# A change to a kernel

A Trainium2 kernel in Tile for eight cores. Each change is traced through the code before it is run; then its result is given, and at the end why.

## The inputs

From the reference program:

~~~python
D_MODEL = 2048
BATCH = 1
SEQ = 256
DEPTH = 1
D_MIX = D_MODEL
ATTN_HEADS = 8
HEAD_DIM = 128
D_ATTN = ATTN_HEADS * HEAD_DIM
SGU_GROUPS = 8
SGU_GROUP_DIM = (D_MIX - D_ATTN) // SGU_GROUPS
D_SGU = SGU_GROUPS * SGU_GROUP_DIM
D_IN = 3 * D_ATTN + 2 * D_SGU
MOBA_BLOCK = 256
MOBA_TOPK = 3
Q_CHUNK = 32
SGU_CHUNK = 128
D_FF = 5632
EPS = 1e-6
NEG_INF = -1e30
kernel_name = 'hymba_moba_sgu_macaron'
_drawn_inputs = setup_float32
def setup_float32(seed: int = 0) -> dict:
    key = jax.random.key(0)
    ks = jax.random.split(key, 20)
    n = lambda k, shape, s: jax.random.normal(k, shape, jnp.float32) * s
    gain = lambda k, shape: 1.0 + 0.05 * jax.random.normal(k, shape, jnp.float32)
    L = DEPTH
    return {
        'x': n(ks[0], (BATCH, SEQ, D_MODEL), 1.0),
        'ffn1_norm': gain(ks[1], (L, D_MODEL)),
        'ffn1_w_gate': n(ks[2], (L, D_MODEL, D_FF), D_MODEL ** -0.5),
        'ffn1_w_up': n(ks[3], (L, D_MODEL, D_FF), D_MODEL ** -0.5),
        'ffn1_w_down': n(ks[4], (L, D_FF, D_MODEL), D_FF ** -0.5),
        'mix_norm': gain(ks[5], (L, D_MODEL)),
        'w_in': n(ks[6], (L, D_MODEL, D_IN), D_MODEL ** -0.5),
        'q_norm': gain(ks[7], (L, HEAD_DIM)),
        'k_norm': gain(ks[8], (L, HEAD_DIM)),
        'sgu_ln_gain': gain(ks[9], (L, D_SGU)),
        'sgu_ln_bias': n(ks[10], (L, D_SGU), 0.02),
        'sgu_w_spatial': n(ks[11], (L, SGU_GROUPS, SGU_CHUNK, SGU_CHUNK), 0.5 * SGU_CHUNK ** -0.5),
        'sgu_b_spatial': 1.0 + 0.1 * jax.random.normal(ks[12], (L, SGU_GROUPS, SGU_CHUNK), jnp.float32),
        'attn_out_gain': gain(ks[13], (L, D_ATTN)),
        'sgu_out_gain': gain(ks[14], (L, D_SGU)),
        'w_out': n(ks[15], (L, D_MIX, D_MODEL), D_MIX ** -0.5),
        'ffn2_norm': gain(ks[16], (L, D_MODEL)),
        'ffn2_w_gate': n(ks[17], (L, D_MODEL, D_FF), D_MODEL ** -0.5),
        'ffn2_w_up': n(ks[18], (L, D_MODEL, D_FF), D_MODEL ** -0.5),
        'ffn2_w_down': n(ks[19], (L, D_FF, D_MODEL), D_FF ** -0.5),
    }
def setup_float32(seed=0):
    import zlib
    import numpy as np
    out = dict(_drawn_inputs(seed))
    spreads = {}
    factors = {'sgu_ln_gain': 7.062, 'sgu_ln_bias': 34.419, 'ffn2_norm': 3.972}
    for name, (base, spread) in spreads.items():
        noise = np.random.default_rng([zlib.crc32(name.encode()), seed]).standard_normal(out[name].shape)
        drawn = base * np.exp(spread * noise) if base else spread * noise
        out[name] = __import__('jax').numpy.asarray(drawn.astype(out[name].dtype))
    for name, factor in factors.items():
        out[name] = (out[name] * factor).astype(out[name].dtype)
    return out
def setup_inputs():
    return {k: jnp.asarray(v).astype(jnp.bfloat16) for k, v in setup_float32(0).items()}
~~~

## The kernel

This version passes the check below. Parts that the changes do not touch are left out, as marked.

~~~python
import contextlib
from concourse import bass, mybir
F32 = mybir.dt.float32
BF16 = mybir.dt.bfloat16
ACT = mybir.ActivationFunctionType
ALU = mybir.AluOpType
AX = mybir.AxisListType
SH = ("core_a", "core_b", "hbm")
EPS = 1e-6
NEG = -1e30
D = 2048
FS = 704
# ... lines 13 to 24 left out
def kernel(tc, ins, outs):
    nc = tc.nc
    out = outs[0]
    groups = [list(range(8))]
    v, s, g, t = nc.vector, nc.scalar, nc.gpsimd, nc.tensor
    with contextlib.ExitStack() as st:
        pool = st.enter_context(tc.sbuf_pool(name="const", bufs=1))
        wp = st.enter_context(tc.sbuf_pool(name="weights", bufs=1))
        work = st.enter_context(tc.sbuf_pool(name="work", bufs=2))
        sm = st.enter_context(tc.sbuf_pool(name="small", bufs=2))
        pb = st.enter_context(tc.psum_pool(name="pb", bufs=1))
        def bank(tag, shape=(128, 512)):
            return pb.tile(list(shape), F32, name=f"bk{tag}", tag=tag)
        ntb = [0]
        def tbank(tag=None):
            ntb[0] += 1
            return pb.tile([128, 4, 128], BF16, name="tb", tag=tag or ("T" if ntb[0] % 2 else "X"))
        E = mybir.EngineType
        st.enter_context(tc.manual_schedule(engines={E.PE, E.SP, E.Activation, E.DVE, E.Pool}))
        ident = pool.tile([128, 128], BF16, name="ident")
        v.memset(ident[:], 1.0)
        g.affine_select(out=ident[:], in_=ident[:], pattern=[[-1, 128]], compare_op=ALU.is_equal, fill=0.0, base=0, channel_multiplier=1)
        one = pool.tile([128, 512], BF16, name="one")
        v.memset(one[:], 1.0)
# ... lines 49 to 55 left out
        loads, hold = [], []
# ... lines 57 to 60 left out
        def ld(out_, in_, depth=DEPTH):
            d = nc.sync.dma_start(out=out_, in_=in_)
            while hold:
                data_dep(d, hold.pop())
            if len(loads) >= depth:
                data_dep(d, loads[-depth])
            loads.append(d)
        gu = [wp.tile([128, 2, FS], BF16, name=f"gu{k}") for k in range(16)]
        dn = [wp.tile([128, D], BF16, name=f"dn{k}") for k in range(6)]
        def load_gu(n, k):
            for j, u in enumerate(("gate", "up")):
                yield ld(gu[k][:, j], ins[f"{n}_w_{u}"][0, k * 128:(k + 1) * 128, :], 4 if n == "ffn2" and k < 3 else DEPTH)
        def load_dn(n, k, c):
            r = 128 if k < 5 else 64
            ld(dn[k][0:r, c * 1024:(c + 1) * 1024], ins[f"{n}_w_down"][0, k * 128:k * 128 + r, c * 1024:(c + 1) * 1024], 4)
        def load_ffn2():
            for k in range(16):
                yield from load_gu("ffn2", k)
            for c in range(2):
                for k in range(6):
                    yield load_dn("ffn2", k, c)
        ld(xs[0][0][:], xv[:, 0, 0])
        for k in range(16):
            list(load_gu("ffn1", k))
            if k in (1, 4, 8):
                for h in range(2):
                    ld(xs[h][(k + 2) // 3][:], xv[:, h, (k + 2) // 3])
        for k in range(6):
            for c in range(2):
                load_dn("ffn1", k, c)
        pid = nc.sync.partition_id()
        w1 = [wp.tile([128, 3, 4, 128], BF16, name=f"w1{k}") for k in range(4)]
        w2 = [wp.tile([128, 2, 4, 128], BF16, name=f"w2{k}") for k in range(4)]
        wiv = ins["w_in"][0].rearrange("(k p) (j c) -> p j k c", p=128, j=5)
        for k in range(4):
            for i, j in ((0, 0), (1, 1), (2, 4)):
                ld(w1[k][:, i], wiv[:, j, 4 * k:4 * k + 4, bass.ds(pid * 128, 128)], 4)
        for k in range(4):
            for i, j in ((0, 2), (1, 3)):
                ld(w2[k][:, i], wiv[:, j, 4 * k:4 * k + 4, bass.ds(pid * 128, 128)], 4)
        wo = [wp.tile([128, 4, 256], BF16, name=f"wo{i}") for i in range(4)]
        wov = ins["w_out"][0].rearrange("(k p) (j c) -> p j k c", p=128, j=2)
        def load_wo():
            for i in range(4):
                for j in range(2):
                    yield ld(wo[i][:, :, j * 128:(j + 1) * 128], wov[:, j, 4 * i:4 * i + 4, bass.ds(pid * 128, 128)], 4)
        aT = [[pool.tile([128, 2, 128], BF16, name=f"aT{h}{i}") for i in range(3)] for h in range(2)]
        for h in range(2):
            v.memset(aT[h][2][64:128, 1], 0.0)
        v.memset(dn[5][64:128, :], 0.0)
        mask = pool.tile([128, 256], BF16, name="mask")
        v.memset(mask[:], 0.0)
        g.affine_select(out=mask[:], in_=mask[:], pattern=[[-1, 256]], compare_op=ALU.is_ge, fill=NEG, base=128, channel_multiplier=1)
        dm = pool.tile([128, 1], F32, name="dm")
        def table(func, after):
            s.activation(out=dm[:], in_=after, func=func)
        table(ACT.Silu, mhalf[:, 0:1])
        pw = bank("X")
        for _ in range(8):
            t.matmul(pw[:], lhsT=one[:, 0:128], rhs=one[:], start=True, stop=True)
        c1 = pool.tile([128, 16], F32, name="c1")
        p = tbank()
        t.transpose(out=p[:, 0, 0:16], in_=vec1[:], identity=ident[0:16, 0:16])
        v.tensor_copy(out=c1[:], in_=p[:, 0, 0:16])
        xT = [[pool.tile([128, 4, 128], BF16, name=f"xT{h}{c}", tag=f"xT{h}{c}") for c in range(4)] for h in range(2)]
        def x_t(h, c):
            p = tbank()
            for i in range(4):
                t.transpose(out=p[:, i], in_=xs[h][c][:, i * 128:(i + 1) * 128], identity=ident[:])
            v.tensor_tensor(out=xT[h][c][:], in0=p[:], in1=c1[:, 4 * c:4 * c + 4].unsqueeze(2).broadcast_to([128, 4, 128]), op=ALU.mult)
        def rsq(out_, in_, eps=EPS):
            v.tensor_scalar(out=out_, in0=in_, scalar1=eps, scalar2=None, op0=ALU.add)
            g.tensor_tensor(out=out_, in0=out_, in1=mhalf[:, 0:out_.shape[1]], op=ALU.pow)
        rs = {}
        xms = [pool.tile([128, 4], F32, name=f"xms{h}") for h in range(2)]
        def x_sq(h, c):
            junk = work.tile([128, 512], BF16, name="junk")
            s.activation(out=junk[:], in_=xs[h][c][:], func=ACT.Square, scale=D ** -0.5, accum_out=xms[h][:, c:c + 1])
        def x_stat(h):
            ms = sm.tile([128, 1], F32, name="ms")
            v.tensor_reduce(out=ms[:], in_=xms[h][:], axis=AX.X, op=ALU.add)
            rs[h] = sm.tile([128, 1], F32, name="rs0")
# ... lines 143 to 152 stand in the diff
            nsem[0] += 1
            inc = cc.remote_dma_broadcast_einops(dst, src, remote_sem=sem, **kw)
            cc.wait_inc(sem, inc, acquire=[dst])
        def a2a(dst, src):
            xch(dst[:], src[:], rearrange="R p S f -> S p R f")
        def ag(dst, src):
            xch(dst[:], src[:], repeat="R p f -> S p R f")
        def take(it, n):
            last = None
            for _ in range(n):
                e = next(it, it)
                if e is it:
                    break
                last = e
            return last
        def gu_steps(h, lhs, banks):
            for k in range(16):
                for (c0, c1_), b in zip(CH, banks):
                    n = c1_ - c0
                    t.matmul(b[:, 0:2 * n], lhsT=lhs(k), rhs=gu[k][:, :, c0:c1_], start=(k == 0), stop=(k == 15))
                    yield
        def act_pre(h, banks, r):
            a = work.tile([128, FS], BF16, name="a")
            act = work.tile([128, FS], BF16, name="act")
            for (c0, c1_), b in zip(CH, banks):
                n = c1_ - c0
                s.activation(out=a[:, c0:c1_], in_=b[:, 0:n], func=ACT.Silu, scale=r[:])
                v.scalar_tensor_tensor(out=act[:, c0:c1_], in0=b[:, n:2 * n], scalar=r[:], in1=a[:, c0:c1_], op0=ALU.mult, op1=ALU.mult)
            return a, act
        def act_tr(h, act, tag=None):
            for i, (c0, c1_) in enumerate(CH):
                p = tbank(tag)
                t.transpose(out=p[:, 0], in_=act[:, c0:c0 + 128], identity=ident[:])
                m = c1_ - c0 - 128
                t.transpose(out=p[0:m, 1], in_=act[:, c0 + 128:c1_], identity=ident[:])
                if i == 0:
                    s.copy(out=aT[h][0][:], in_=p[:, 0:2])
                elif i == 1:
                    v.tensor_copy(out=aT[h][1][:], in_=p[:, 0:2])
                else:
# ... lines 193 to 238 stand in the diff
        kT = [pool.tile([128, 128], BF16, name=f"kT{h}") for h in range(2)]
        vv = [pool.tile([128, 2, 128], BF16, name=f"vv{h}") for h in range(2)]
# ... lines 241 to 247 stand in the diff
        CG = 0.044715
        KG = (2 / 3.141592653589793) ** 0.5
        class Mix:
            def __init__(self, h, bs, bg, bo):
                self.h, self.n = h, h + 1
                self.bs, self.bo, self.bg = bs, bo, bg
                self.snd = work.tile([128, 260], BF16, name="msnd")
                self.nst = sm.tile([128, 2], F32, name="mst")
                self.jk = work.tile([128, 128], BF16, name="jk")
            def stat(self):
                h = self.h
                self.r, ms = gathered_rs(ag1[h], "rsm")
                self.em = sm.tile([128, 2], F32, name="em")
                for i, e in enumerate((EPS, 4 * EPS)):
                    v.tensor_scalar(out=self.em[:, i:i + 1], in0=ms[:], scalar1=EPS, scalar2=e, op0=ALU.add, op1=ALU.mult)
                self.rg = sm.tile([128, 1], F32, name="rg")
                v.tensor_scalar(out=self.rg[:], in0=self.r[:], scalar1=CG * KG, scalar2=None, op0=ALU.mult)
            def mask(self):
                n = self.n
                self.ps = bank(self.bs, (128, 256))
                t.matmul(self.ps[:, 0:128 * n], lhsT=ident[:], rhs=mask[:, 256 - 128 * n:256], start=True, stop=False)
            def qk(self, p, pg):
                self.pg = pg
                fs = []
                for j, nm in ((1, "fk"), (0, "fqr")):
                    ms2 = sm.tile([128, 1], F32, name="m" + nm)
                    s.activation(out=self.jk[:], in_=p[:, j], func=ACT.Square, scale=128 ** -0.5, accum_out=ms2[:])
                    f = sm.tile([128, 1], F32, name=nm)
                    v.tensor_scalar(out=f[:], in0=ms2[:], scalar1=self.em[:, 0:1], scalar2=None, op0=ALU.add)
                    g.tensor_tensor(out=f[:], in0=f[:], in1=mhalf[:, 0:1], op=ALU.pow)
                    fs.append(f)
                self.q = work.tile([128, 128], BF16, name="q")
                self.k = work.tile([128, 128], BF16, name="k")
                s.copy(out=self.q[:], in_=p[:, 0])
                v.tensor_scalar(out=self.k[:], in0=p[:, 1], scalar1=fs[0][:], scalar2=None, op0=ALU.mult)
                self.fr = fs[1]
            def fqs(self):
                self.fq = sm.tile([128, 2], F32, name="fq")
                for i, e in enumerate((128 ** -0.5, -(128 ** -0.5))):
                    v.tensor_scalar(out=self.fq[:, i:i + 1], in0=self.fr[:], scalar1=e, scalar2=None, op0=ALU.mult)
            def tq(self):
                self.pq = tbank("T")
                t.transpose(out=self.pq[:, 0], in_=self.q[:], identity=ident[:])
# ... lines 291 to 297 stand in the diff
                n, ps = self.n, self.ps
                for j in range(n):
                    t.matmul(ps[:, j * 128:(j + 1) * 128], lhsT=self.qT[:], rhs=kT[j][:], start=False, stop=(j == n - 1))
            def smax(self):
                n, ps = self.n, self.ps
                mx = sm.tile([128, 1], F32, name="mx")
                v.tensor_reduce(out=mx[:], in_=ps[:, 0:128 * n], axis=AX.X, op=ALU.max)
                self.nm = sm.tile([128, 1], F32, name="nm")
                v.tensor_tensor(out=self.nm[:], in0=mx[:], in1=self.fq[:, 1:2], op=ALU.mult)
            def sexp(self):
                n, ps = self.n, self.ps
                self.pe = work.tile([128, 256], BF16, name="pe")
                self.sx = sm.tile([128, 1], F32, name="sumx")
                s.activation(out=self.pe[:, 0:128 * n], in_=ps[:, 0:128 * n], func=ACT.Exp, scale=self.fq[:, 0:1], bias=self.nm[:], accum_out=self.sx[:])
            def norm(self):
                n, sx = self.n, self.sx
                ri = sm.tile([128, 1], F32, name="ri")
                v.reciprocal(out=ri[:], in_=sx[:])
                v.tensor_scalar(out=self.pe[:, 0:128 * n], in0=self.pe[:, 0:128 * n], scalar1=ri[:], scalar2=None, op0=ALU.mult)
            def tp(self):
                n = self.n
                pp = tbank("T")
                for j in range(n):
                    t.transpose(out=pp[:, j], in_=self.pe[:, j * 128:(j + 1) * 128], identity=ident[:])
                self.pT = work.tile([128, 2, 128], BF16, name="pT")
                v.tensor_copy(out=self.pT[:, 0:n], in_=pp[:, 0:n])
            def gelu(self, p, nm, lin=None):
                z = work.tile([128, 128], F32, name=nm)
                s.activation(out=z[:], in_=p, func=ACT.Square, scale=self.r[:])
                yield z
                v.scalar_tensor_tensor(out=z[:], in0=z[:], scalar=1 / CG, in1=p, op0=ALU.add, op1=ALU.mult)
                yield z
                s.activation(out=z[:], in_=z[:], func=ACT.Tanh, scale=self.rg[:])
                yield z
                v.scalar_tensor_tensor(out=z[:], in0=z[:], scalar=1.0, in1=p if lin is None else lin, op0=ALU.add, op1=ALU.mult)
                yield z
            def gate1(self, n):
                if n:
                    if not hasattr(self, "zg"):
                        self.zg = self.gelu(self.pg[:, 0], "zg")
                    self.z = take(self.zg, n)
            def u1(self, n):
                if not hasattr(self, "zu"):
                    self.zu = self.gelu(self.p2[:, 1], "zu", vv[self.h][:, 1])
                self.uz = take(self.zu, n)
            def gate2(self):
                z = self.z
                bs = sm.tile([128, 6], F32, name="bs")
                v.bn_stats(out=bs[:], in_=z[:])
                self.mv = sm.tile([128, 2], F32, name="mv")
                v.bn_aggr(out=self.mv[:], in_=bs[:])
                self.rl = sm.tile([128, 1], F32, name="rl")
                v.tensor_tensor(out=self.rl[:], in0=self.mv[:, 1:2], in1=self.em[:, 1:2], op=ALU.add)
                g.tensor_tensor(out=self.rl[:], in0=self.rl[:], in1=mhalf[:, 0:1], op=ALU.pow)
            def gate3(self):
                t1 = work.tile([128, 128], F32, name="t1")
                v.scalar_tensor_tensor(out=t1[:], in0=self.z[:], scalar=self.mv[:, 0:1], in1=lng[:, 0], op0=ALU.subtract, op1=ALU.mult)
                self.t1 = t1
            def gate4(self):
                self.gn = work.tile([128, 128], BF16, name="gn")
                v.tensor_scalar(out=self.gn[:], in0=self.t1[:], scalar1=self.rl[:], scalar2=None, op0=ALU.mult)
            def spatial(self):
                pm = bank(self.bg, (128, 128))
                t.matmul(pm[:], lhsT=wsT[:], rhs=lng[:, 1], start=True, stop=False)
                t.matmul(pm[:], lhsT=wsT[:], rhs=self.gn[:], start=False, stop=True)
                self.pm = pm
            def val(self):
                s.activation(out=vv[self.h][:], in_=self.p2[:], func=ACT.Copy, scale=self.r[:])
            def u(self):
                self.sg = work.tile([128, 128], BF16, name="sg")
                v.scalar_tensor_tensor(out=self.sg[:], in0=self.pm[:], scalar=hb[:], in1=self.uz[:], op0=ALU.add, op1=ALU.mult)
            def pv(self):
                n = self.n
                pt, pf = bank(self.bo[0], (128, 128)), bank(self.bo[1], (128, 128))
                for j in range(n):
                    t.matmul(pt[:], lhsT=self.pT[:, j], rhs=vv[j][:, 0], start=(j == 0), stop=(j == n - 1))
                for j in range(n):
                    t.matmul(pf[:], lhsT=vv[j][:, 0], rhs=self.pT[:, j], start=(j == 0), stop=(j == n - 1))
                s.activation(out=self.jk[:], in_=pt[:], func=ACT.Square, scale=1 / 32.0, accum_out=self.nst[:, 0:1])
                v.tensor_scalar(out=self.snd[:, 0:128], in0=pf[:], scalar1=c2[:, 6:7], scalar2=None, op0=ALU.mult)
            def fin1(self):
                self.pgt = tbank("X")
                t.transpose(out=self.pgt[:, 0], in_=self.sg[:], identity=ident[:])
                s.activation(out=self.jk[:], in_=self.sg[:], func=ACT.Square, scale=1 / 32.0, accum_out=self.nst[:, 1:2])
            def fin2(self):
                snd, pg = self.snd, self.pgt
                v.tensor_scalar(out=snd[:, 128:256], in0=pg[:, 0], scalar1=c2[:, 7:8], scalar2=None, op0=ALU.mult)
                v.tensor_copy(out=snd[:, 256:258], in_=self.nst[:])
                d = v.tensor_tensor(out=snd[:, 258:260], in0=self.nst[:], in1=snd[:, 256:258], op=ALU.subtract)
# ... lines 387 to 424 stand in the diff
            for k in range(6):
                t.matmul(b[:], lhsT=aT[h][k // 2][:, k % 2], rhs=rhs[0](dn[k]), start=(k == 0), stop=(k == 5))
                yield b
        def down_n(h, rhs):
            return take(down_g(h, rhs), 6)
        def warm(n, tag="X"):
            b = bank(tag)
            for _ in range(n):
                t.matmul(b[:], lhsT=one[:, 0:128], rhs=one[:], start=True, stop=True)
        bA = [bank(f"A{i}") for i in range(3)]
        bB = [bank(f"B{i}") for i in range(3)]
        sA = gu_steps(0, lambda k: xT[0][k // 4][:, k % 4], bA)
        sB = gu_steps(1, lambda k: xT[1][k // 4][:, k % 4], bB)
        x_t(0, 0)
        x_t(1, 0)
        for k in range(16):
            if k in (3, 7, 11):
                for h in range(2):
                    x_t(h, k // 4 + 1)
            take(sA, 3)
            if k in (1, 5, 9, 13):
                x_sq(0, k // 4)
                x_sq(1, k // 4)
            if k == 13:
                x_stat(0)
                x_stat(1)
            take(sB, 1 + k % 2)
        vec2 = pool.tile([9, 128], BF16, name="vec2")
        gpid = g.partition_id()
        for i, nm in enumerate(("mix_norm", "ffn2_norm")):
            g.dma_start(out=vec2[2 * i:2 * i + 2], in_=ins[nm][0].rearrange("(j c) -> j c", j=2)[:, bass.ds(gpid * 128, 128)])
        for i, nm in enumerate(("q_norm", "k_norm", "attn_out_gain", "sgu_out_gain")):
            g.dma_start(out=vec2[4 + i:5 + i], in_=ins[nm][0:1, :])
        g.dma_start(out=vec2[8:9], in_=ins["sgu_b_spatial"][0, 0:1, :])
        lng = pool.tile([128, 2, 128], BF16, name="lng")
        g.dma_start(out=lng[:, 0], in_=ins["sgu_ln_gain"][0:1, :].broadcast_to([128, 128]))
        g.dma_start(out=lng[:, 1], in_=ins["sgu_ln_bias"][0:1, :].broadcast_to([128, 128]))
        wsp = pool.tile([128, 128], BF16, name="wsp")
        g.dma_start(out=wsp[:], in_=ins["sgu_w_spatial"][0, 0])
        xo = pool.tile([128, 2, 256], BF16, name="xo")
        for j in range(2):
            g.dma_start(out=xo[:, :, j * 128:(j + 1) * 128],
                        in_=ins["x"][0].rearrange("(h p) (j c) -> p h j c", p=128, j=2)[:, :, j, bass.ds(gpid * 128, 128)])
        a, act = act_pre(0, bA, rs[0])
# ... lines 469 to 476 stand in the diff
                t.matmul(dA[n][:], lhsT=aT[0][k // 2][:, k % 2], rhs=dn[k][:, n * 512:(n + 1) * 512], start=(k == 0), stop=(k == 5))
            if k == 4:
                c2 = pool.tile([128, 9], F32, name="c2")
                p = tbank("T")
                t.transpose(out=p[:, 0, 0:9], in_=vec2[:], identity=ident[0:9, 0:9])
                v.tensor_copy(out=c2[:], in_=p[:, 0, 0:9])
                g.affine_select(out=wsp[:], in_=wsp[:], pattern=[[-1, 128]], compare_op=ALU.is_ge, fill=0.0, base=0, channel_multiplier=1)
                wsT = pool.tile([128, 128], BF16, name="wsT")
                t.transpose(out=p[:, 1], in_=wsp[:], identity=ident[:])
                v.tensor_scalar(out=wsT[:], in0=p[:, 1], scalar1=0.5, scalar2=None, op0=ALU.mult)
                gqk = pool.tile([128, 1], F32, name="gqk")
                v.tensor_tensor(out=gqk[:], in0=c2[:, 4:5], in1=c2[:, 5:6], op=ALU.mult)
                hb = pool.tile([128, 1], F32, name="hb")
                v.tensor_scalar(out=hb[:], in0=c2[:, 8:9], scalar1=0.5, scalar2=None, op0=ALU.mult)
                gm = pool.tile([128, 2], F32, name="gm")
# ... lines 492 to 535 stand in the diff
        mA.gate2()
        mA.p2, = take(w, 16)
        mA.gate3()
# ... lines 539 to 589 stand in the diff
        mB.u1(2)
        mB.val()
        take(sA, 9)
        mB.gate3()
        mB.norm()
        mB.u1(1)
        mB.gate4()
        mB.tp()
        mB.u1(1)
        mB.spatial()
        take(sA, 2)
        mB.u()
        mB.pv()
        take(sA, 3)
# ... lines 604 to 616 stand in the diff
        rB, _ = gathered_rs(ag2[1], "rs2")
        bB = [bank(f"B{i}") for i in range(3)]
        sB = gu_steps(1, l2(1), bB)
        take(sB, 6)
        for _ in range(3):
            take(aA, 1)
            take(sB, 2)
        ov = out[0].rearrange("(h p) (j r f) -> h j p r f", h=2, j=2, r=8)
        def rs_send(i, ys):
            xch(rs2[i][:], ys[:], rearrange="R p S f -> S p R f")
        def fin_sum(i, tag):
            b = bank(tag, (128, 128))
            for r in range(8):
# ... lines 630 to 651 stand in the diff
        aB = act_tr(1, act, "T")
        d = down_g(0, (cols1(3), "X"))
        take(d, 5)
        take(aB, 1)
        b = take(d, 1)
        fin_sum(0, "A0")
        take(aB, 1)
# ... lines 659 to 669 stand in the diff
        for q, tg in ((0, "A1"), (1, "X")):
            b = bank(tg, (128, 256))
            for k in range(6):
                t.matmul(b[:], lhsT=aT[1][k // 2][:, k % 2], rhs=dn[k][:, 1536 + q * 256:1792 + q * 256], start=(k == 0), stop=(k == 5))
            o = ys[:, 4 + 2 * q:6 + 2 * q]
            i = b[:].rearrange("p (r f) -> p r f", r=2)
            (v.tensor_copy if q else s.copy)(out=o, in_=i)
        rs_send(3, ys)
        fin_sum(3, "B0")
~~~

## The check

Each version is built for the chip and then run in the instruction-level simulator with its race detector on. The run must end, and the outputs must be finite and agree with the reference within bounds. A version can fail by a data race, a semaphore race, a deadlock, NaN or inf, wrong values, a read of memory that it has not written, or a refusal by the build. The simulator fills memory that was never written with NaN and refuses most reads of bytes that still belong to an earlier tile. Tile gives a tile its slot at its first write; tiles of one tag take their slots in the order in which the code first writes them, while other ready work may be reordered; a deadlock over slots is found when the kernel is built. The race detector takes semaphore waits and drains, with what follows from them, as order. Queue order serves between TensorE's matmuls and transposes, except in the row-tile case below; on another engine it does not order a compute instruction's write after an earlier compute instruction's read, whatever the distance. It also counts as data races, when nothing orders them, two engines on one PSUM bank and 32-partition quadrant, reads included; two matmuls from different row tiles of one tiling mode into one bank and quadrant; and two Pool instructions in which different Q7 cores both read or both write the same 16 partitions, the cores being counted from each operand's start partition. A wait on an engine's compute instruction covers its earlier compute instructions. Most reads of SBUF or PSUM bytes last written under another tensor's name are refused, padding included.

## Change 1, to the kernel above

~~~diff
--- before.py
+++ after.py
@@ -143,10 +143,13 @@
             rsq(rs[h][:], ms[:])
         def xt(name, shape):
             return [pool.tile(shape, BF16, name=f"{name}{h}") for h in range(2)]
-        rs1, ag1, agm, ag2 = xt("rs1", [128, 8, 256]), xt("ag1", [128, 8, 258]), xt("agm", [128, 8, 260]), xt("ag2", [128, 8, 258])
+        def xt2(name, shapes):
+            return [[pool.tile([128, 8, n], BF16, name=f"{name}{h}{j}") for j, n in enumerate(shapes)] for h in range(2)]
+        agm = xt("agm", [128, 8, 260])
+        rs1, ag1, ag2 = xt2("rs1", (128, 128)), xt2("ag1", (128, 130)), xt2("ag2", (128, 132))
         rs2, agf = ([pool.tile([128, 8, 128], BF16, name=f"{nm}{i}") for i in range(4)] for nm in ("rs2", "agf"))
-        bufs = [b for l in (rs1, ag1, agm, ag2, rs2, agf) for b in l]
-        cc = st.enter_context(tc.collective(replica_groups=groups, shared_outs=[b[:] for b in bufs], sems=16))
+        bufs = [b for l in (*rs1, *ag1, agm, *ag2, rs2, agf) for b in l]
+        cc = st.enter_context(tc.collective(replica_groups=groups, shared_outs=[b[:] for b in bufs], sems=22))
         nsem = [0]
         def xch(dst, src, **kw):
             sem = cc.sems[nsem[0]]
@@ -193,46 +196,62 @@
                     s.copy(out=aT[h][2][:, 0], in_=p[:, 0])
                     s.copy(out=aT[h][2][0:64, 1], in_=p[0:64, 1])
                 yield
-        def ys_out(ys, n, b):
-            o = ys[:, 4 * (n % 2):4 * (n % 2) + 4, (n // 2) * 128:(n // 2) * 128 + 128]
+        def piece(j):
+            return work.tile([128, 8, 128], BF16, name="ys", tag=f"ys{j}")
+        def put(ys, n, b, eng):
+            o = ys[:, 4 * (n % 2):4 * (n % 2) + 4]
             i = b[:].rearrange("p (r f) -> p r f", r=4)
-            if n % 2:
-                return s.copy(out=o, in_=i)
-            return v.tensor_copy(out=o, in_=i)
+            return (s.copy if eng else v.tensor_copy)(out=o, in_=i)
         def put_stat(dst, stat):
-            v.tensor_copy(out=dst[:, 0:1], in_=stat)
-            return v.tensor_tensor(out=dst[:, 1:2], in0=stat, in1=dst[:, 0:1], op=ALU.subtract)
+            n = stat.shape[1]
+            v.tensor_copy(out=dst[:, 0:n], in_=stat)
+            return v.tensor_tensor(out=dst[:, n:2 * n], in0=stat, in1=dst[:, 0:n], op=ALU.subtract)
         def gathered_rs(buf, n):
             ms = sm.tile([128, 1], F32, name="gms")
-            v.tensor_reduce(out=ms[:], in_=buf[:, :, 256:258], axis=AX.XY, op=ALU.add)
+            v.tensor_reduce(out=ms[:], in_=buf[1][:, :, 128:], axis=AX.XY, op=ALU.add)
             r = sm.tile([128, 1], F32, name=n)
             rsq(r[:], ms[:])
             return r, ms
         x1 = {}
-        def x1_sum(h, tags):
-            sq = [work.tile([128, 128], BF16, name=f"sq{j}") for j in range(2)]
-            snd = work.tile([128, 258], BF16, name="snd1")
-            for j in range(2):
-                b = bank(tags[j], (128, 128))
-                for r in range(8):
-                    t.matmul(b[:], lhsT=rs1[h][:, r, j * 128:(j + 1) * 128], rhs=ident[:], start=(r == 0), stop=False)
-                t.matmul(b[:], lhsT=xo2[:, h, j * 128:(j + 1) * 128], rhs=ident[:], start=False, stop=True)
-                s.activation(out=sq[j][:], in_=b[:], func=ACT.Square, scale=0.5 * D ** -0.5)
-                v.tensor_scalar(out=snd[:, j * 128:(j + 1) * 128], in0=b[:], scalar1=gm[:, j:j + 1], scalar2=None, op0=ALU.mult)
-                yield sq, snd
-        def x1_send(h, tag, sq, snd):
+        x1s = {}
+        def x1_sum(h, j, tag):
+            sq = work.tile([128, 128], BF16, name=f"sq{j}")
+            snd = work.tile([128, 128 + 2 * j], BF16, name=f"snd1{j}")
+            b = bank(tag, (128, 128))
+            for r in range(8):
+                t.matmul(b[:], lhsT=rs1[h][j][:, r], rhs=ident[:], start=(r == 0), stop=False)
+            t.matmul(b[:], lhsT=xo2[:, h, j * 128:(j + 1) * 128], rhs=ident[:], start=False, stop=True)
+            def send():
+                d = v.tensor_scalar(out=snd[:, 0:128], in0=b[:], scalar1=gm[:, j:j + 1], scalar2=None, op0=ALU.mult)
+                if j == 0:
+                    ag(ag1[h][0], snd)
+                return d
+            def square():
+                s.activation(out=sq[:], in_=b[:], func=ACT.Square, scale=0.5 * D ** -0.5)
+            if j == 0:
+                d = send()
+                square()
+            else:
+                square()
+                d = send()
+            x1s[h, j] = sq, snd
+            return d
+        def x1_send(h, tag):
             b = bank(tag, (128, 1))
             for j in range(2):
-                t.matmul(b[:], lhsT=sq[j][:], rhs=one[:, 0:1], start=(j == 0), stop=(j == 1))
-            d = put_stat(snd[:, 256:258], b[:])
-            ag(ag1[h], snd)
+                t.matmul(b[:], lhsT=x1s[h, j][0][:], rhs=one[:, 0:1], start=(j == 0), stop=(j == 1))
+            snd = x1s[h, 1][1]
+            d = put_stat(snd[:, 128:130], b[:])
+            ag(ag1[h][1], snd)
             return d
         def x1_keep(h, tag):
             b = bank(tag, (128, 256))
-            for r in range(8):
-                t.matmul(b[:], lhsT=ident[:], rhs=rs1[h][:, r], start=(r == 0), stop=False)
-                yield
-            t.matmul(b[:], lhsT=ident[:], rhs=xo2[:, h], start=False, stop=True)
+            for j in range(2):
+                c = slice(j * 128, (j + 1) * 128)
+                for r in range(8):
+                    t.matmul(b[:, c], lhsT=ident[:], rhs=rs1[h][j][:, r], start=(r == 0), stop=False)
+                    yield
+                t.matmul(b[:, c], lhsT=ident[:], rhs=xo2[:, h, c], start=False, stop=True)
             x1[h] = pool.tile([128, 256], F32, name=f"x1{h}", tag=f"xT{h}0")
             s.activation(out=x1[h][:], in_=b[:], func=ACT.Copy, scale=0.5)
             yield
@@ -241,7 +260,7 @@
         def w_in(h, w, parts):
             ps = [bank(tag, (128, n, 128)) for _, n, tag in parts]
             for k in range(16):
-                l = ag1[h][:, k % 8, (k // 8) * 128:(k // 8) * 128 + 128]
+                l = ag1[h][k // 8][:, k % 8, 0:128]
                 for p, (j, n, _) in zip(ps, parts):
                     t.matmul(p[:], lhsT=l, rhs=w[k // 4][:, j:j + n, k % 4], start=(k == 0), stop=(k == 15))
                 yield ps
@@ -291,7 +310,7 @@
                 self.qT = work.tile([128, 128], BF16, name="qT")
                 v.tensor_scalar(out=self.qT[:], in0=self.pq[:, 0], scalar1=gqk[:], scalar2=None, op0=ALU.mult)
             def tk(self):
-                pk = tbank("X")
+                pk = tbank("T" if self.h else "X")
                 t.transpose(out=pk[:, 0], in_=self.k[:], identity=ident[:])
                 s.copy(out=kT[self.h][:], in_=pk[:, 0])
             def score(self):
@@ -387,38 +406,42 @@
                 ag(agm[self.h], snd)
                 return d
         x2 = {}
-        def w_out(h, tag):
+        def w_stat(h):
             ms = sm.tile([128, 2], F32, name="wms")
             v.tensor_reduce(out=ms[:], in_=agm[h][:, :, 256:260].rearrange("p r (l a) -> p a r l", a=2), axis=AX.XY, op=ALU.add)
             r2 = sm.tile([128, 2], F32, name="wr")
             rsq(r2[:], ms[:])
-            pa, ps = bank(tag[0], (128, 256)), bank(tag[1], (128, 256))
-            for a, p in enumerate((pa, ps)):
+            return r2, sm.tile([128, 2], F32, name="nst")
+        def w_out(h, j, tags, st):
+            c = slice(j * 128, (j + 1) * 128)
+            r2, nst = st
+            x2b = work.tile([128, 128], BF16, name=f"x2b{j}")
+            tmp = work.tile([128, 128], F32, name=f"wtmp{j}")
+            for a in range(2):
+                p = bank(tags[a], (128, 128))
                 for r in range(8):
                     k = a * 8 + r
-                    t.matmul(p[:], lhsT=agm[h][:, r, a * 128:(a + 1) * 128], rhs=wo[k // 4][:, k % 4], start=(r == 0), stop=(r == 7))
-                    if k == 7:
-                        tmp = work.tile([128, 256], F32, name="wtmp")
-                        v.scalar_tensor_tensor(out=tmp[:], in0=pa[:], scalar=r2[:, 0:1], in1=x1[h][:], op0=ALU.mult, op1=ALU.add)
+                    t.matmul(p[:], lhsT=agm[h][:, r, a * 128:(a + 1) * 128], rhs=wo[k // 4][:, k % 4, c], start=(r == 0), stop=(r == 7))
+                    if r < 7:
+                        yield
+                v.scalar_tensor_tensor(out=(x2b if a else tmp)[:], in0=p[:], scalar=r2[:, a:a + 1], in1=tmp[:] if a else x1[h][:, c], op0=ALU.mult, op1=ALU.add)
+                if a == 0:
                     yield
-            x2b = work.tile([128, 256], BF16, name="x2b")
-            v.scalar_tensor_tensor(out=x2b[:], in0=ps[:], scalar=r2[:, 1:2], in1=tmp[:], op0=ALU.mult, op1=ALU.add)
-            nst = sm.tile([128, 1], F32, name="nst")
-            j2 = work.tile([128, 256], BF16, name="j2", tag="junk")
-            s.activation(out=j2[:], in_=x2b[:], func=ACT.Square, scale=D ** -0.5, accum_out=nst[:])
-            yield x2b, nst, tmp, ps, r2
-        def x2_keep(h, x2b, nst, tmp, ps, r2):
-            x2[h] = pool.tile([128, 256], F32, name=f"x2{h}", tag=f"xT{h}1")
-            v.scalar_tensor_tensor(out=x2[h][:], in0=ps[:], scalar=r2[:, 1:2], in1=tmp[:], op0=ALU.mult, op1=ALU.add)
-        def x2_send(h, x2b, nst, tmp, ps, r2):
-            snd = work.tile([128, 258], BF16, name="snd")
+            j2 = work.tile([128, 128], BF16, name="j2", tag="junk")
+            s.activation(out=j2[:], in_=x2b[:], func=ACT.Square, scale=D ** -0.5, accum_out=nst[:, j:j + 1])
+            yield x2b, tmp, p
+        def x2_keep(h, j, st, w):
+            if j == 0:
+                x2[h] = [pool.tile([128, 128], F32, name=f"x2{h}{i}", tag=f"xT{h}{1 + i}") for i in range(2)]
+            v.scalar_tensor_tensor(out=x2[h][j][:], in0=w[2][:], scalar=st[0][:, 1:2], in1=w[1][:], op0=ALU.mult, op1=ALU.add)
+        def x2_send(h, j, st, w):
+            snd = work.tile([128, 128 + 4 * j], BF16, name=f"snd2{j}")
             pn = tbank("T")
-            for j in range(2):
-                t.transpose(out=pn[:, j], in_=x2b[:, j * 128:(j + 1) * 128], identity=ident[:])
-            v.tensor_tensor(out=snd[:, 0:256].rearrange("p (j f) -> p j f", j=2), in0=pn[:, 0:2],
-                            in1=c2[:, 2:4].unsqueeze(2).broadcast_to([128, 2, 128]), op=ALU.mult)
-            d = put_stat(snd[:, 256:258], nst[:])
-            ag(ag2[h], snd)
+            t.transpose(out=pn[:, 0], in_=w[0][:], identity=ident[:])
+            d = v.tensor_scalar(out=snd[:, 0:128], in0=pn[:, 0], scalar1=c2[:, 2 + j:3 + j], scalar2=None, op0=ALU.mult)
+            if j:
+                d = put_stat(snd[:, 128:132], st[1][:])
+            ag(ag2[h][j], snd)
             return d
         def down_g(h, rhs):
             b = bank(rhs[1])
@@ -469,8 +492,6 @@
         take(sB, 4)
         for _ in act_tr(0, act):
             take(sB, 1)
-        ysA = work.tile([128, 8, 256], BF16, name="ys", tag="ys")
-        ysB = work.tile([128, 8, 256], BF16, name="ys", tag="ys")
         dA = [bank(tg) for tg in ("A0", "A1", "A2", "X")]
         for k in range(6):
             for n in range(4):
@@ -492,44 +513,51 @@
                 v.tensor_scalar(out=gm[:], in0=c2[:, 0:2], scalar1=0.5, scalar2=None, op0=ALU.mult)
                 xo2 = pool.tile([128, 2, 256], BF16, name="xo2")
                 v.tensor_scalar(out=xo2[:], in0=xo[:], scalar1=2.0, scalar2=None, op0=ALU.mult)
-            take(sB, 1 if k < 5 else 48)
-        for n in range(4):
-            ys_out(ysA, n, dA[n])
-        a2a(rs1[0], ysA)
+            if k < 5:
+                take(sB, 1)
+        for j in range(2):
+            ys = piece(j)
+            put(ys, 2 * j, dA[2 * j], 0)
+            put(ys, 2 * j + 1, dA[2 * j + 1], 1)
+            a2a(rs1[0][j], ys)
+        take(sB, 7)
+        x1_sum(0, 0, "A0")
+        take(sB, 48)
         a, act = act_pre(1, bB, rs[1])
-        sq, snd = take(x1_sum(0, ("A0", "A1")), 2)
+        x1_sum(0, 1, "A1")
         aB = act_tr(1, act)
         take(aB, 1)
-        x1_send(0, "A0", sq, snd)
+        x1_send(0, "A2")
         take(aB, 3)
         table(ACT.Exp, a[:, FS - 1:FS])
         def cols1(n):
             return lambda w: w[:, n * 512:(n + 1) * 512]
         mA, mB = Mix(0, "A0", "A1", ("A0", "A2")), Mix(1, "B0", "B1", ("B0", "B2"))
-        ys_out(ysB, 0, down_n(1, (cols1(0), "B0")))
-        d1 = down_g(1, (cols1(1), "B1"))
-        take(d1, 3)
+        ysB = [piece(j) for j in range(2)]
+        put(ysB[0], 0, down_n(1, (cols1(0), "B0")), 0)
+        put(ysB[0], 1, down_n(1, (cols1(1), "B1")), 1)
+        a2a(rs1[1][0], ysB[0])
+        put(ysB[1], 2, down_n(1, (cols1(2), "B2")), 0)
         mA.stat()
         pqk, pg = take(w_in(0, w1, ((0, 2, "A0"), (2, 1, "A1"))), 16)
         mA.qk(pqk, pg)
         mA.gate1(2)
-        ys_out(ysB, 1, take(d1, 3))
-        ys_out(ysB, 2, down_n(1, (cols1(2), "B2")))
+        x1_sum(1, 0, "B1")
         w = w_in(0, w2, ((0, 2, "A2"),))
+        d3 = down_g(1, (cols1(3), "B0"))
+        take(d3, 3)
         mA.tk()
         mA.tq()
         mA.fqs()
         mA.mask()
         mA.gate1(1)
-        d3 = down_g(1, (cols1(3), "B0"))
-        take(d3, 3)
+        b3 = take(d3, 3)
         mA.score()
         mA.smax()
-        b3 = take(d3, 3)
         lw = load_wo()
         take(lw, 2)
-        hold.append(ys_out(ysB, 3, b3))
-        a2a(rs1[1], ysB)
+        hold.append(put(ysB[1], 3, b3, 1))
+        a2a(rs1[1][1], ysB[1])
         take(lw, 5)
         mA.sexp()
         mA.gate1(1)
@@ -539,51 +567,54 @@
         mA.norm()
         mA.u1(1)
         mA.gate4()
+        x1_sum(1, 1, "X")
         mA.tp()
         mA.u1(1)
         mA.val()
         mA.spatial()
-        xs1 = x1_sum(1, ("B1", "B2"))
+        hold.append(x1_send(1, "X"))
+        mB.stat()
+        wi = w_in(1, w1, ((0, 2, "B0"), (2, 1, "B1")))
+        wj = w_in(1, w2, ((0, 2, "B2"),))
+        take(wi, 6)
         mA.u1(2)
-        take(xs1, 1)
         mA.u()
         mA.pv()
-        sq, snd = take(xs1, 1)
+        take(wi, 2)
+        take(wj, 2)
         mA.fin1()
-        hold.append(x1_send(1, "B0", sq, snd))
         hold.append(mA.fin2())
-        list(x1_keep(0, "X"))
-        list(x1_keep(1, "T"))
+        take(wj, 6)
         take(lw, 1)
         lf = load_ffn2()
         take(lf, 6)
-        mB.stat()
-        wi = w_in(1, w1, ((0, 2, "B0"), (2, 1, "B1")))
-        take(wi, 8)
-        wA = take(w_out(0, ("A1", "A2")), 17)
-        take(wi, 4)
-        hold.append(x2_send(0, *wA))
-        take(lf, 19)
-        x2_keep(0, *wA)
-        def l2(h):
-            return lambda k: ag2[h][:, k % 8, (k // 8) * 128:(k // 8) * 128 + 128]
-        rA, _ = gathered_rs(ag2[0], "rs2")
-        bA = [bank(f"A{i}") for i in range(3)]
-        sA = gu_steps(0, l2(0), bA)
-        pqk, pg = take(wi, 4)
+        pqk, pg = take(wi, 8)
         mB.qk(pqk, pg)
+        list(x1_keep(0, "X"))
+        st = w_stat(0)
+        wa = take(w_out(0, 0, ("A0", "A1"), st), 16)
+        wb = w_out(0, 1, ("A2", "X"), st)
+        take(wb, 8)
+        hold.append(x2_send(0, 0, st, wa))
+        wb = take(wb, 8)
+        x2_keep(0, 0, st, wa)
         mB.gate1(2)
-        w = w_in(1, w2, ((0, 2, "B2"),))
-        take(w, 10)
         mB.tk()
         mB.tq()
+        hold.append(x2_send(0, 1, st, wb))
+        x2_keep(0, 1, st, wb)
+        take(lf, 19)
         mB.fqs()
         mB.mask()
         mB.gate1(1)
-        take(w, 2)
+        mB.p2, = take(wj, 8)
         mB.score()
         mB.smax()
-        mB.p2, = take(w, 4)
+        list(x1_keep(1, "T"))
+        def l2(h):
+            return lambda k: ag2[h][k // 8][:, k % 8, 0:128]
+        bA = [bank(f"A{i}") for i in range(3)]
+        sA = gu_steps(0, l2(0), bA)
         mB.sexp()
         mB.gate1(1)
         mB.gate2()
@@ -604,13 +635,20 @@
         mB.fin1()
         hold.append(mB.fin2())
         take(lf, 7)
+        rA, _ = gathered_rs(ag2[0], "rs2")
         table(ACT.Silu, mB.pe[:, 0:1])
         take(sA, 12)
-        wB = take(w_out(1, ("B0", "B1")), 17)
+        st = w_stat(1)
+        wa = take(w_out(1, 0, ("B0", "B1"), st), 16)
+        wb = w_out(1, 1, ("B2", "X"), st)
+        take(wb, 8)
+        hold.append(x2_send(1, 0, st, wa))
+        wb = take(wb, 8)
+        x2_keep(1, 0, st, wa)
         take(sA, 4)
-        hold.append(x2_send(1, *wB))
+        hold.append(x2_send(1, 1, st, wb))
+        x2_keep(1, 1, st, wb)
         take(lf, 99)
-        x2_keep(1, *wB)
         take(sA, 48)
         a, act = act_pre(0, bA, rA)
         aA = act_tr(0, act, "T")
@@ -630,22 +668,16 @@
                 t.matmul(b[:], lhsT=ident[:], rhs=rs2[i][:, r], start=(r == 0), stop=(r == 7))
             x3 = work.tile([128, 128], BF16, name="x3")
             h, j = i // 2, i % 2
-            v.scalar_tensor_tensor(out=x3[:], in0=b[:], scalar=0.5, in1=x2[h][:, j * 128:(j + 1) * 128], op0=ALU.mult, op1=ALU.add)
+            v.scalar_tensor_tensor(out=x3[:], in0=b[:], scalar=0.5, in1=x2[h][j][:], op0=ALU.mult, op1=ALU.add)
             xch(agf[i][:], x3[:], repeat="R p f -> S p R f")
             nc.sync.dma_start(out=ov[h, j], in_=agf[i][:])
-        def piece():
-            return work.tile([128, 8, 128], BF16, name="ysp", tag="ys")
-        def put(ys, n, b, eng):
-            o = ys[:, 4 * (n % 2):4 * (n % 2) + 4]
-            i = b[:].rearrange("p (r f) -> p r f", r=4)
-            (s.copy if eng else v.tensor_copy)(out=o, in_=i)
         take(sB, 12)
-        ys = piece()
+        ys = piece(0)
         put(ys, 0, down_n(0, (cols1(0), "A0")), 0)
         put(ys, 1, down_n(0, (cols1(1), "A1")), 1)
         rs_send(0, ys)
         take(sB, 12)
-        ys1 = piece()
+        ys1 = piece(1)
         put(ys1, 2, down_n(0, (cols1(2), "A2")), 0)
         take(sB, 48)
         a, act = act_pre(1, bB, rB)
@@ -659,11 +691,11 @@
         put(ys1, 3, b, 0)
         rs_send(1, ys1)
         take(aB, 2)
-        ys = piece()
+        ys = piece(0)
         put(ys, 0, down_n(1, (cols1(0), "B0")), 0)
         put(ys, 1, down_n(1, (cols1(1), "B1")), 1)
         rs_send(2, ys)
-        ys = piece()
+        ys = piece(1)
         fin_sum(1, "A0")
         put(ys, 2, down_n(1, (cols1(2), "B2")), 0)
         fin_sum(2, "A2")
~~~

### Trace

1. Hunks in order.
   - `rs1`, `ag1`, `ag2` become per-half buffers `[h][j]`. `sems` goes from 16 to 22.
   - `ys_out` becomes `piece`/`put` with tags `ys0`/`ys1`. `put_stat` takes n columns, and `gathered_rs` reads `buf[1][:, :, 128:]`.
   - `x1_sum`, `x1_send` and `x1_keep` are split by half. `w_in` indexes `ag1[h][k // 8]`.
   - `tk` uses bank T for h=1.
   - `w_out` is split by half, with `w_stat`; `x2` becomes two tiles on tags `xT{h}1` and `xT{h}2`.
   - The main sequence is reordered over banks A0–A2, B0–B2, X and T.
   - `fin_sum` reads `x2[h][j]`, and the late `piece`/`put` move up.

2. Are there enough semaphores? Each `xch` takes `cc.sems[nsem[0]]` once. The calls are rs1 4, ag1 4, agm 2, ag2 4, rs2 4 and agf 4, which makes 22 and equals `sems=22`. Each exchange has its own semaphore, so no increment can meet another exchange's wait.

3. Column mapping of the pieces. D splits as j·1024 + r·128 + f. `put(ys, 2 * j, ...)` fills r 0–3 and `put(ys, 2 * j + 1, ...)` fills r 4–7, so n=0,1 make half 0 and n=2,3 make half 1. Both halves of the 8 slots are written before `a2a`. For core half B, `ysB[0]` gets n=0,1 and `ysB[1]` gets n=2, then n=3 from `b3`, before its `a2a`. Every byte sent is written.

4. Shapes and written bytes of the sends. `snd1` for j=0 is 128 wide and fully written by `send()`. For j=1 it is 130 wide; `send()` writes 0:128 and `put_stat(snd[:, 128:130], b[:])` writes 128 and 129. `snd2` for j=1 is 132 wide: 0:128 from the transpose, 128:130 high parts and 130:132 low parts, since `n = stat.shape[1]` is 2. `nst` columns 0 and 1 are written by the two `accum_out`s before `x2_send(h, 1, ...)`. `gathered_rs` then sums 8×2 entries for ag1 and 8×4 for ag2, which is the whole square sum in each case.

5. Are the contraction indices still right? `w_in` at k=0 reads `ag1[h][0][:, 0, 0:128]`, at k=7 slot 7 of half 0, at k=8 slot 0 of half 1, at k=15 slot 7 of half 1. This matches k = 8j + r of the weight rows; `l2` does the same with ag2.

6. Generator counts.
   - `w_out` yields 7, then 1 after the a=0 multiply-add, then 7, then the final triple: 16. `take(..., 16)` and `take(wb, 8)` twice both return the triple.
   - `wi` takes 6+2+8=16; `wj` takes 2+6+8=16; `d3` takes 3+3.
   - `sB` has had 24+4+3+5=36 steps before 7 more; `take(sB, 48)` ends it before `act_pre(1, bB, ...)`.
   - `lw` takes 2+5+1=8 before `w_out`. `gate1` for B takes 2+1+1=4.

7. Does a bank get a new first write while an older tile still has later accesses? The schedule is manual, so this would be a deadlock if one of those later accesses sits behind work that needs the new write.
   - A0: `dA[0]`, `x1_sum(0,0)`, pqk, `ps`, `pt`, `w_out(0,0)` a=0, `bA`. Each earlier tile's last read is written first: `qk` before `mask`, `sexp` before `pv`.
   - A1: `dA[1]`, `x1_sum(0,1)`, pg, `pm`, `w_out(0,0)` a=1, `bA`. `x2_keep(0, 0, ...)` reads A1 before `sA` starts.
   - A2: `dA[2]`, `x1_send(0)`, `p2`, `pf`, `w_out(0,1)` a=0, `bA`. Closed likewise.

8. X and T.
   - X: `mA.tk`, `x1_sum(1,1)`, `x1_send(1)`, `fin1`, `x1_keep(0)`, `w_out(0,1)` a=1, `mB.fin1`, `w_out(1,1)` a=1. `x2_keep(0, 1, ...)`, the last reader of the sixth, precedes `mB.fin1`. `mB.tk` in X would fall while `wb`'s tile is live there, but its tag is `"T" if self.h else "X"`, so it goes to T.
   - T: `mA.tq`, `mA.tp`, `x2_send(0,0)`, `mB.tk`, `mB.tq`, `x2_send(0,1)`, `x1_keep(1)`, `mB.tp`, two sends. Each is consumed in the method that writes it.

9. B banks. B1: down n=1 is copied, then `x1_sum(1,0)`, pg of `wi`, `pm`, `w_out(1,0)`. B0: n=0, n=3 (copied by `put` before `wi`), pqk, `ps`, `pt`, `w_out(1,0)`. B2: n=2, `p2`, `pf`, `w_out(1,1)` a=0. `x2_keep(1, ...)` for both halves precedes the new `bB`. No overlap appears.

10. Two start flags in one bank: `x1_keep` runs group j=0 on columns 0:128 to its end, then starts j=1 on 128:256. The Trainium skill's PSUM page states that a first matmul clears the written bits of the bank, not the data, and that a later matmul without the flag overwrites where the bit is clear. No later matmul adds to j=0's columns, so its sums stand for the ACT copy.

11. Accesses of ACT and DVE to one bank: `send()` reads `b` on DVE and `square()` reads it on ACT. Tile orders two engines on one bank of a tensor; the square of `x2b` beside `x2_keep` reads SBUF. The vector operations take one PSUM input each: `in0=p[:]` with `tmp` or `x1` in SBUF. No Pool instruction touches PSUM.

12. Reused tags and names. `x2` halves are 512 bytes on 1024-byte `xT` slots whose ffn1 readers ended long before. `x1[0]` is made by `x1_keep(0, "X")` before `w_out(0, ...)`, and `x1[1]` before `w_out(1, ...)`. `st = w_stat(0)` rebinds the name of the exit stack, but the `with` already holds its exit and no printed later line calls `st.enter_context`. Space: ag2 grows by 64 bytes, while ys, rs1, ag1, wtmp and x2b keep their totals.

13. Sync-queue waits: `hold` entries `x1_send(1)`, `fin2` and `x2_send` depend on weights loaded before them. Before `take(lf, 7)`, 25 ffn2 loads cover gu 0–11, while `sA` has taken 9+2+3=14 steps, reaching k=4. No stale ffn1 weight is read, and no cycle forms.

14. Weighing: every suspicion closed in the printed lines. The riskiest new access is bank X in `w_out(0, 1)`, live across `mB.tk`; the `tk` tag line closes it. Lines left out could still use `xT{h}2`. The forecast is that the version passes.

Verdict before the run: it passes the check (chance of passing: 83 in 100).

### Result

The version passed the check.

## Why change 1 passed

A near version deadlocked:

~~~text
concourse.bass_interp.DeadlockException: Deadlock detected!
Tile tb_1024 (needed by I-1025, InstMatmult from kernel.py::314) is waiting for a slot of tag 'X' of pool 'pb' (bufs=1); all of that tag's slots are held by bkX_1006.
If the tiles on a line above must be live at the same time, raise bufs= for their tag or give some of them another tag.
Core 0, ins I-1026, InstTensorCopy from kernel.py::315 deadlocked waiting for instruction I-1025, InstMatmult from kernel.py::314 to complete in instruction I-1026
Core 0, ins I-1028, InstMatmult from kernel.py::309 deadlocked waiting for instruction I-1025, InstMatmult from kernel.py::314 to start in instruction I-1028
[cut]
~~~

From that version to this one:

~~~diff
--- before.py
+++ after.py
@@ -311,5 +311,5 @@
                 v.tensor_scalar(out=self.qT[:], in0=self.pq[:, 0], scalar1=gqk[:], scalar2=None, op0=ALU.mult)
             def tk(self):
-                pk = tbank("X")
+                pk = tbank("T" if self.h else "X")
                 t.transpose(out=pk[:, 0], in_=self.k[:], identity=ident[:])
                 s.copy(out=kT[self.h][:], in_=pk[:, 0])
~~~

The most fragile place is PSUM bank X, which has one slot (`bufs=1`). The a=1 half of `w_out(0, 1, ("A2", "X"), st)` is written by `wb = take(wb, 8)` and last read by `x2_keep(0, 1, st, wb)`, through `in0=w[2][:]`. Between them, in code order, stand `mB.tk()` and `mB.tq()`. The line that keeps this right is `pk = tbank("T" if self.h else "X")`: mB has h=1, so its transpose goes to T. T's previous tile, from `x2_send(0, 0, st, wa)`, has its reader already issued.

The near version has `tbank("X")`. Its message says that tile tb_1024, needed by I-1025 (the transpose in `tk`), waits for tag 'X', held by bkX_1006. In the printed order that is the `w_out` tile: the X tile before it, from `x1_keep(0, "X")`, has had its only read issued, and no other X tile is written before `mB.tk()`. I-1026, the `kT` copy, waits for I-1025 to complete. I-1028, the transpose in `tq`, waits for I-1025 to start.

The code gives the rest, which the cut message does not print: the `qT` scaling on the Vector engine waits for I-1028 and stands before the Vector read in `x2_keep(0, 1, ...)` that would free X. So the cycle closes. The deciding rule, from the check's text and the message, is that tiles of one tag are first written in code order and a slot passes on only after the holder's last access.

On a chip. No chip run of this version is shown, and a pass in the simulator leaves that open.

The trace in hindsight. Step 8 decided it: it lists X's tenants, names `x2_keep(0, 1, ...)` as the last reader of the `w_out` tile, and closes the clash with the `tk` tag line. The near version's message bears this out. Recounts agree: 22 exchanges, 16 yields in `w_out`, 36 earlier `sB` steps, 14 `sA` steps, 64 bytes of growth in `ag2`. Step 14 left open whether left-out lines use `xT{h}2`; the pass settles that no such use fails the check.

To carry over. When a split makes a single-slot PSUM tile live longer, list every first write to its tag in code order and check that the holder's last read is issued before the next one, and does not sit behind work that needs it.
